# A change to a kernel

A Trainium2 kernel in Tile. Each change is traced through the code before it is run; then its result is given, and at the end why.

## The inputs

From the reference program:

~~~python
D_MODEL = 1024
BATCH = 1
SEQ = 1024
DEPTH = 2
CTX_LEN = 256
GRID_W = 64
ROPE_BASE = 10000.0
NORM_EPS = 1e-6
NEG_INF = -1e30
A_HEADS = 8
A_KV_HEADS = 2
A_HEAD_DIM = 64
A_WIDTH = A_HEADS * A_HEAD_DIM
A_KV_WIDTH = A_KV_HEADS * A_HEAD_DIM
WINDOW = 128
A_BLOCK = 128
B_GROUPS = 8
B_WIDTH = D_MODEL // 2
B_GROUP_DIM = B_WIDTH // B_GROUPS
CHUNK = 128
EVEN_MIX = A_WIDTH + B_WIDTH
EVEN_SPLITS = [A_WIDTH, A_WIDTH + A_KV_WIDTH, A_WIDTH + 2 * A_KV_WIDTH,
               A_WIDTH + 2 * A_KV_WIDTH + B_WIDTH, A_WIDTH + 2 * A_KV_WIDTH + 2 * B_WIDTH]
EVEN_IN = A_WIDTH + 2 * A_KV_WIDTH + 2 * B_WIDTH + EVEN_MIX
C_HEADS = 16
C_NOPE = 64
C_ROPE = 32
C_V = 64
Q_RANK = 256
KV_RANK = 128
C_WIDTH = C_HEADS * C_V
ODD_SPLITS = [Q_RANK, Q_RANK + KV_RANK, Q_RANK + KV_RANK + C_ROPE]
ODD_IN = Q_RANK + KV_RANK + C_ROPE + C_WIDTH
Q_BLOCK = 128
N_EVEN = (DEPTH + 1) // 2
N_ODD = DEPTH // 2
kernel_name = 'hybrid_dit_window_gmlp_mla'
_drawn_inputs = setup_inputs
def setup_inputs(seed: int = 0) -> dict:
    key = jax.random.key(seed)
    ks = jax.random.split(key, 24)
    f32 = jnp.float32
    def nrm(k, shape, s=1.0):
        return jax.random.normal(k, shape, f32) * s
    def w(k, shape, fan_in, g=1.0):
        return nrm(k, shape, g * fan_in ** -0.5)
    def gain(k, shape):
        return 1.0 + nrm(k, shape, 0.05)
    return {
        'x': nrm(ks[0], (BATCH, SEQ, D_MODEL)),
        'c': nrm(ks[1], (BATCH, D_MODEL)),
        'ctx': nrm(ks[2], (BATCH, CTX_LEN, D_MODEL)),
        'c_ctx': nrm(ks[3], (D_MODEL,)),
        'norm_g': gain(ks[4], (DEPTH, D_MODEL)),
        'w_ada': w(ks[5], (DEPTH, D_MODEL, 3 * D_MODEL), D_MODEL, 0.5),
        'b_ada': nrm(ks[6], (DEPTH, 3 * D_MODEL), 0.02),
        'w_in0': w(ks[7], (N_EVEN, D_MODEL, EVEN_IN), D_MODEL),
        'sink0': nrm(ks[8], (N_EVEN, A_HEADS), 0.5),
        'gm_ln_g': gain(ks[9], (N_EVEN, B_WIDTH)),
        'gm_ln_b': nrm(ks[10], (N_EVEN, B_WIDTH), 0.02),
        'gm_ws': w(ks[11], (N_EVEN, B_GROUPS, CHUNK, CHUNK), CHUNK),
        'gm_bs': 1.0 + nrm(ks[12], (N_EVEN, B_GROUPS, CHUNK), 0.02),
        'w_out0': w(ks[13], (N_EVEN, EVEN_MIX, D_MODEL), EVEN_MIX),
        'w_in1': w(ks[14], (N_ODD, D_MODEL, ODD_IN), D_MODEL),
        'q_norm': gain(ks[15], (N_ODD, Q_RANK)),
        'w_qb': w(ks[16], (N_ODD, Q_RANK, C_HEADS * (C_NOPE + C_ROPE)), Q_RANK),
        'kv_norm': gain(ks[17], (N_ODD, KV_RANK)),
        'w_kvb': w(ks[18], (N_ODD, KV_RANK, C_HEADS * (C_NOPE + C_V)), KV_RANK),
        'w_out1': w(ks[19], (N_ODD, C_WIDTH, D_MODEL), C_WIDTH),
        'final_g': gain(ks[20], (D_MODEL,)),
    }
def setup_inputs(seed=0):
    import zlib
    import numpy as np
    out = dict(_drawn_inputs(seed))
    spreads = {}
    factors = {'ctx': 6.076,
     'norm_g': 4.853,
     'b_ada': 4.366,
     'sink0': 8.0,
     'gm_ln_g': 8.0,
     'gm_ln_b': 8.0,
     'gm_bs': 8.0,
     'q_norm': 8.0,
     'w_qb': 3.225,
     'kv_norm': 8.0}
    for name, (base, spread) in spreads.items():
        noise = np.random.default_rng([zlib.crc32(name.encode()), seed]).standard_normal(out[name].shape)
        drawn = base * np.exp(spread * noise) if base else spread * noise
        out[name] = __import__('jax').numpy.asarray(drawn.astype(out[name].dtype))
    for name, factor in factors.items():
        out[name] = (out[name] * factor).astype(out[name].dtype)
    return out
~~~

## The kernel

This version passes the check below. Parts that the changes do not touch are left out, as marked.

~~~python
from contextlib import ExitStack
import concourse.bass as bass
import concourse.tile as tile
from concourse import mybir
from concourse.masks import make_identity
F32 = mybir.dt.float32
F32R = mybir.dt.float32r
BF16 = mybir.dt.bfloat16
AF = mybir.ActivationFunctionType
ALU = mybir.AluOpType
AX = mybir.AxisListType
PSUM = bass.MemoryType.PSUM
DRAM = bass.MemoryType.DRAM
P = 128
D = 1024
KC = D // P
TL = 1024
TC = 256
T = TL + TC
NT = T // P
NTL = TL // P
GROUPS = [(0, 512), (512, 512), (1024, 256)]
EPS = 1e-6
NEG = -1e30
# ... lines 25 to 30 stand in the diff
ORDER0 = 'S0 D Q S1 M D S2 A1 S3 D A2 P HV HG S4 D U A3 X I F'.split()
WAIT = 4
LOS = 'VVVVVGVV'
class Kernel:
    def __init__(self, tc, ins, out):
        self.tc = tc
        self.nc = tc.nc
        self.i = ins
        self.out = out
        self.n = 0
        self.loads = []
    def nm(self, s):
        self.n += 1
        return f"{s}_{self.n}"
    def pool(self, es, name, bufs=1, **kw):
        return es.enter_context(self.tc.tile_pool(name=name, bufs=bufs, **kw))
    def t(self, pool, shape, dt, tag, bufs=None):
        kw = {} if bufs is None else {"bufs": bufs}
        return pool.tile(shape, dt, tag=tag, name=self.nm(tag), **kw)
    def psum(self, tag, bufs=1):
        return self.t(self.ps, [P, 512], F32, tag, bufs=bufs)
    def wide(self):
        self.nwide += 1
        return self.psum(("tm", "acc")[self.nwide % 2]), self.psum("b", 2)
    def bank(self):
        return self.psum("s", 4)
    def hi(self, eng, hi, src):
        nc = self.nc
        if eng == "A":
            nc.scalar.copy(hi, src)
        elif eng == "V":
            nc.vector.tensor_copy(hi, src)
        else:
            nc.gpsimd.tensor_copy(hi, src)
    def lo(self, eng, lo, src, hi):
        e = self.nc.vector if eng == "V" else self.nc.gpsimd
        e.tensor_tensor(lo, src, hi.bitcast(F32), op=ALU.subtract)
    def mm3(self, out, ah, al, bh, bl, start, stop):
        mm = self.nc.tensor.matmul
        mm(out, lhsT=ah, rhs=bh, start=start, stop=False)
        mm(out, lhsT=ah, rhs=bl, start=False, stop=False)
        mm(out, lhsT=al, rhs=bh, start=False, stop=stop)
    def rstd(self, v, n):
        nc = self.nc
        r = self.t(self.small, [P, n], F32, "rs_r", bufs=4)
        w = self.t(self.small, [P, n], F32, "rs_w", bufs=4)
        nc.gpsimd.tensor_tensor(r, v, self.mhalf[:, 0:n], op=ALU.pow)
        nc.vector.tensor_tensor(w, r, r, op=ALU.mult)
        nc.vector.tensor_tensor(w, w, v, op=ALU.mult)
        nc.vector.tensor_scalar(w, w, -0.5, 1.5, op0=ALU.mult, op1=ALU.add)
        nc.vector.tensor_tensor(r, r, w, op=ALU.mult)
        return r
    def rms(self, ss, n, width):
        v = self.t(self.small, [P, n], F32, "rs_v", bufs=4)
        self.nc.vector.tensor_scalar(v, ss, 1.0 / width, EPS, op0=ALU.mult, op1=ALU.add)
        return self.rstd(v, n)
    def load(self, out, src):
        ins = self.nc.sync.dma_start(out, src)
        for prev in self.loads[-2:]:
            self.tc.add_manual_dep(ins.ins, prev.name,
                                   mybir.DependencyInfo(mybir.DependencyClass.NoSync, mybir.DependencyReason.DATA),
                                   reason="load order")
        self.loads.append(ins.ins)
        return ins
    def raw(self, src, shape, load=None):
        r = self.t(self.rawp, [P, D], F32, "raw", bufs=2)
# ... lines 97 to 102 left out
        (load or self.nc.sync.dma_start)(v, src)
        return v
    def wblock(self, pool, src, kc=KC, eng=("A", "G"), load=None, bufs=4):
        return self.wsplit(pool, self.raw(src, [P, kc, P], load), kc, eng, bufs)
    def wsplit(self, pool, raw, kc=KC, eng=("A", "G"), bufs=4):
        step = min(4, kc)
        out = []
        for k in range(0, kc, step):
            h = self.t(pool, [P, step, P], F32R, "w_hi", bufs=bufs)
            l = self.t(pool, [P, step, P], F32R, "w_lo", bufs=bufs)
            self.hi(eng[0], h, raw[:, k:k + step])
            self.lo(eng[1], l, raw[:, k:k + step], h)
            out += [(h[:, j], l[:, j]) for j in range(step)]
        return out
    def project(self, w, xh, xl, g0, gn):
        ps = self.bank()[:, 0:gn]
        for _ in self.project_steps(ps, w, xh, xl, g0, gn, len(w)):
            pass
        return ps
    def project_steps(self, ps, w, xh, xl, g0, gn, step):
        for k, (wh, wl) in enumerate(w):
            self.mm3(ps, wh, wl, xh[:, k, g0:g0 + gn], xl[:, k, g0:g0 + gn], k == 0, k == len(w) - 1)
            if k % step == step - 1 and k < len(w) - 1:
                yield
    def silu2(self, out, ps):
        nc = self.nc
        nc.scalar.activation(out, ps, AF.Tanh, scale=0.5)
        nc.vector.scalar_tensor_tensor(out, out, 1.0, ps, op0=ALU.add, op1=ALU.mult)
    def run(self):
        nc = self.nc
        with ExitStack() as es:
            self.cp = cp = self.pool(es, "const")
# ... lines 135 to 137 left out
            self.small = self.pool(es, "small", bufs=2)
            self.rawp = self.pool(es, "raws")
            self.ident = cp.tile([P, P], F32, name="ident")
            make_identity(nc, self.ident)
            self.ones = cp.tile([P, 64], F32, name="ones")
            nc.vector.memset(self.ones, 1.0)
            self.identb = cp.tile([P, P], BF16, name="identb")
            nc.vector.tensor_copy(self.identb, self.ident)
            self.mhalf = cp.tile([P, 16], F32, name="mhalf")
            nc.vector.memset(self.mhalf, -0.5)
            self.m_prev = cp.tile([P, P], BF16, name="m_prev")
            self.m_next = cp.tile([P, P], BF16, name="m_next")
# ... lines 150 to 153 left out
            self.q_d = dr.tile([512, T], F32, name="q_d")
            self.u_d = dr.tile([512, T], F32, name="u_d")
            self.y_d = dr.tile([D, T], F32, name="y_d")
            self.ga_d = dr.tile([512, T], F32, name="ga_d")
            self.s0_d = dr.tile([NT, 2, 2, 2, P], F32, name="s0_d")
            self.r0_d = dr.tile([NT, 2, 2, 2, P], F32, name="r0_d")
            self.c_d = dr.tile([D, TL], F32, name="c_d")
            self.x1_d = dr.tile([TL, D], F32, name="x1_d")
            self.g1_d = dr.tile([D, TL], F32, name="g1_d")
            self.pe_d = dr.tile([512, TL], F32, name="pe_d")
            self.s_d = dr.tile([8, 2, TL], F32, name="s_d")
            self.r_d = dr.tile([8, 2, TL], F32, name="r_d")
            self.gate_d = dr.tile([4, 2, 512], F32, name="gate_d")
            self.aT = [cp.tile([P, 2, KC], F32, name=f"aT{l}") for l in range(2)]
            self.sT = [cp.tile([P, 2, KC], F32, name=f"sT{l}") for l in range(2)]
            self.layer0_in()
            self.layer0_out()
            self.layer1_in()
# ... lines 172 to 204 stand in the diff
        tp = ps
        for j in range(4):
            nc.tensor.transpose(tp[:, j * P:(j + 1) * P], at[:, j * P:(j + 1) * P], self.ident)
        ad = self.t(self.wap, [P, 4, 4, 2], F32, "ad", bufs=1)
        nc.vector.tensor_copy(ad, tp.rearrange("p (j g q) -> p j g q", j=4, g=4)[:, :, :, 0:2])
# ... lines 210 to 218 stand in the diff
            self.nc.sync.dma_start(g[:, h], self.gate_d[2 * layer + h, r].partition_broadcast(P))
        return g
    def layer0_in(self):
        nc, i = self.nc, self.i
        es_h = ExitStack()
        hp = self.pool(es_h, "hT0")
        hh = hp.tile([P, KC, T], F32R, name="h0h")
# ... lines 226 to 350 stand in the diff
        es_m = ExitStack()
        mp = self.pool(es_m, "mp", bufs=2, side="right")
        vwh = mp.tile([P, KC, 640], F32R, name="vwh", bufs=1)
        vwl = mp.tile([P, KC, 640], F32R, name="vwl", bufs=1)
        wsT = mp.tile([P, 8, P], F32, name="wsT", bufs=1)
        lng = mp.tile([P, 512], F32, name="lng", bufs=1)
        lnb = mp.tile([P, 512], F32, name="lnb", bufs=1)
        bsb = mp.tile([P, 4, P], F32, name="bsb", bufs=1)
        nc.sync.dma_start(wsT, i["wsT"])
        nc.sync.dma_start(lng, i["ln_g"].partition_broadcast(P))
        nc.sync.dma_start(lnb, i["ln_b"].partition_broadcast(P))
        for hf in range(2):
            nc.sync.dma_start(bsb[64 * hf:64 * hf + 64], i["bs"][hf].partition_broadcast(64))
        for j in range(4):
            w = self.wblock(wp, i["w0"][j])
            for g0, gn in GROUPS:
                ps = self.project(w, hh, hl, g0, gn)
                nc.scalar.activation(sg[:, j, g0:g0 + gn], ps, AF.Gelu)
            for k in range(2 * j, 2 * j + 2):
                raw = self.raw(i["wv"][k], [P, 640])
                self.hi("A", vwh[:, k], raw)
                self.lo("V", vwl[:, k], raw, vwh[:, k])
        def spatial(t, z):
            tp = self.bank()
# ... lines 375 to 378 left out
            nc.vector.tensor_tensor(tv, tv, bsb, op=ALU.add)
            u = sg[:, :, t * P:(t + 1) * P]
            nc.vector.tensor_tensor(u, u, tv, op=ALU.mult)
            nc.sync.dma_start(self.u_d[:, t * P:(t + 1) * P].rearrange("(a p) c -> p a c", p=P), u)
        wa0 = self.wblock(wp, i["w0"][13])
        prev = None
        for t in range(NT):
            ps = self.wide()
            for hf in range(2):
                for k in range(KC):
                    self.mm3(ps[hf][:, 0:320], hh[:, k, t * P:(t + 1) * P],
                             hl[:, k, t * P:(t + 1) * P], vwh[:, k, hf * 320:(hf + 1) * 320],
                             vwl[:, k, hf * 320:(hf + 1) * 320], k == 0, k == KC - 1)
            nc.vector.tensor_copy(self.vt[:, t], ps[0][:, 0:P])
# ... lines 393 to 395 left out
            st = self.t(self.small, [P, nc.vector.BN_STATS_DIM], F32, "bnst")
            nc.vector.bn_stats(st, z)
            mv = self.t(self.small, [P, 2], F32, "bnmv")
            nc.vector.bn_aggr(mv, st)
            v = self.t(self.small, [P, 1], F32, "lnv")
            nc.vector.tensor_scalar_add(v, mv[:, 1:2], EPS)
            r = self.rstd(v, 1)
            nc.vector.tensor_scalar(z, z, mv[:, 0:1], r[:, 0:1], op0=ALU.subtract, op1=ALU.mult)
            nc.gpsimd.tensor_tensor(z, z, lng, op=ALU.mult)
            nc.gpsimd.tensor_tensor(z, z, lnb, op=ALU.add)
# ... lines 406 to 408 left out
        wa1 = self.wblock(wp, i["w0"][14])
        first = [self.project(wa0, hh, hl, *GROUPS[0])]
        spatial(*prev)
        first += [self.project(wa0, hh, hl, g0, gn) for g0, gn in GROUPS[1:]]
        es_m.close()
        es_b.close()
        ap = self.pool(self.es_at, "attA", bufs=2, side="right")
        es_g = ExitStack()
        gp = self.pool(es_g, "gp", bufs=2, side="right")
        bank = lambda: self.psum("b", 2)
        order = [(0, "a"), (1, "a"), (0, "b"), (2, "a"), (1, "b"), (3, "a"), (2, "b"), (3, "b")]
        blocks = [wa0, wa1]
        def gate(n):
# ... lines 422 to 426 left out
            for g0, gn in GROUPS:
# ... lines 428 to 439 left out
                dst = self.y_d[512 + j * P:512 + (j + 1) * P] if kind == "b" else self.ga_d[j * P:(j + 1) * P]
# ... lines 441 to 460 left out
    def load_wo(self):
# ... lines 462 to 468 left out
        raws = []
        def fetch():
            n = len(raws)
            if n < KC:
                r = self.t(self.o0, [P, D], F32, "x", bufs=3) if n % 5 < 3 else self.t(self.rawp, [P, D], F32, "raw", bufs=2)
                self.load(r, self.i["w_out0"][order[n] * P:(order[n] + 1) * P, :])
                raws.append(r)
# ... lines 476 to 484 left out
    def attention0(self, ap):
        nc, i = self.nc, self.i
        scale = 64 ** -0.5
        W = 4 * P
        mm = nc.tensor.matmul
        raw = ap.tile([P, 8], F32, name="sink", bufs=1)
# ... lines 491 to 511 left out
        def scores(n, j):
            qt, kv = units[n]
            kh, kl = self.kk[kv]
# ... lines 515 to 642 left out
    def layer0_out(self):
# ... lines 644 to 646 left out
        def front(t):
# ... lines 648 to 668 left out
            for h in range(2):
                cols = slice(h * 512, (h + 1) * 512)
# ... lines 671 to 674 left out
            ss = self.t(self.small, [P, 2], F32, "ss1")
            for h in range(2):
                cols = slice(h * 512, (h + 1) * 512)
# ... lines 678 to 684 left out
        def back(t, x, ss):
            r = self.rms(ss[:, 0:1], 1, D)
            rr = 0 if t < NTL else 1
            nc.vector.tensor_scalar_mul(x, x, r[:, 0:1])
            for c0 in range(0, KC, 4):
                tp = self.bank()
                hf = self.t(op, [P, 4, P], F32, "hf")
                for c in range(c0, c0 + 4):
                    nc.tensor.transpose(tp[:, (c % 4) * P:(c % 4 + 1) * P], x[:, c * P:(c + 1) * P], self.ident)
                for c in range(c0, c0 + 4):
                    nc.scalar.activation(hf[:, c % 4], tp[:, (c % 4) * P:(c % 4 + 1) * P], AF.Identity,
                                         bias=self.sT[1][:, rr, c:c + 1], scale=self.aT[1][:, rr, c:c + 1])
                dh = self.h1h[:, c0:c0 + 4, t * P:(t + 1) * P]
                self.hi("V", dh, hf)
                self.lo("G", self.h1l[:, c0:c0 + 4, t * P:(t + 1) * P], hf, dh)
        prev = None
        for t in range(NT):
            cur = (t, *front(t))
            if t == 0:
                self.es_at.close()
                self.es_h1 = ExitStack()
                hp = self.pool(self.es_h1, "hT1", side="right")
                self.h1h = hp.tile([P, KC, T], F32R, name="h1h")
                self.h1l = hp.tile([P, KC, T], F32R, name="h1l")
                self.g1p = self.pool(self.es_h1, "g1a", side="right")
            if t == NT - 3:
                w = self.wblock(self.g1p, i["w1g"][0], eng=("A", "V"), bufs=2)
            back(*prev) if prev else None
            prev = cur
        self.gate1(0, w, GROUPS[0], self.o0)
        back(*prev)
        self.w1first = w
        self.es_o0.close()
        self.es_wo.close()
    def gate1(self, j, w, group, pool):
        g0, gn = group
        ps = self.project(w, self.h1h, self.h1l, g0, gn)
        if pool is self.o0:
            gg = self.t(pool, [P, KC, P], F32, "yf").rearrange("p k c -> p (k c)")[:, 0:gn]
        elif pool is self.rawp:
            gg = self.t(pool, [P, D], F32, "raw", bufs=2)[:, 0:gn]
# ... lines 726 to 729 left out
    def layer1_in(self):
        nc, i = self.nc, self.i
        self.es_l1 = ExitStack()
        lp = self.pool(self.es_l1, "lat")
        self.qnh = lp.tile([P, 2, TL], F32R, name="qnh")
        self.qnl = lp.tile([P, 2, TL], F32R, name="qnl")
        self.kvh = lp.tile([P, T], F32R, name="kvh")
        self.kvl = lp.tile([P, T], F32R, name="kvl")
        self.pk = lp.tile([P, T], F32, name="pk")
        qn = lp.tile([P, 2], F32, name="qn")
        kn = lp.tile([P, 1], F32, name="kn")
        gp = self.pool(self.es_h1, "g1", bufs=2, side="right")
        es_r = ExitStack()
        rp = self.pool(es_r, "r1", bufs=2, side="right")
        cct = rp.tile([P, TL], F32, name="cct", bufs=1)
        sct = rp.tile([P, TL], F32, name="sct", bufs=1)
        def gates(js):
            for j in js:
                w = self.wblock(gp, i["w1g"][j])
                for group in GROUPS[:2]:
                    self.gate1(j, w, group, gp if j < 7 else self.rawp)
        self.gate1(0, self.w1first, GROUPS[1], gp)
        gates([1])
        es = ExitStack()
        ip = self.pool(es, "in1", bufs=2)
        wh = ip.tile([P, KC, 416], F32R, name="w1h", bufs=1)
        wl = ip.tile([P, KC, 416], F32R, name="w1l", bufs=1)
        for k in range(KC):
            raw = self.raw(i["w1a"][k * P:(k + 1) * P, 0:416], [P, 416])
            self.hi("A", wh[:, k], raw)
            self.lo("V", wl[:, k], raw, wh[:, k])
        nc.sync.dma_start(cct, i["cc"])
        nc.sync.dma_start(sct, i["sc"])
        nc.sync.dma_start(qn, i["qnT"])
        nc.sync.dma_start(kn, i["kvnT"])
        swap = [k ^ 8 for k in range(32)]
        def transposes(g0, gn, toks):
            n = gn // P
            srcs = ([(0, P), (P, 2 * P)] if g0 < TL else []) + [(256, 384), (320, 416)]
            for a, b in srcs:
                m = b - a
                tp = self.bank()
                for j in range(n):
                    nc.tensor.transpose(tp[:m, j * P:(j + 1) * P], toks[j][:, a:b], self.ident)
                cols = slice(g0, g0 + gn)
                f = self.t(ip, [P, 512], F32, "f1")
                if a < 256:
                    c = a // P
                    nc.scalar.mul(f[:, :gn], tp[:, :gn], qn[:, c:c + 1])
                    self.hi("V", self.qnh[:, c, cols], f[:, :gn])
                    self.lo("V", self.qnl[:, c, cols], f[:, :gn], self.qnh[:, c, cols])
                elif a == 256:
                    nc.scalar.mul(f[:, :gn], tp[:, :gn], kn[:, 0:1])
                    self.hi("V", self.kvh[:, cols], f[:, :gn])
                    self.lo("V", self.kvl[:, cols], f[:, :gn], self.kvh[:, cols])
                else:
                    r = slice(64, 96)
                    pk = self.pk[r, cols]
                    nc.scalar.copy(pk, tp[r, :gn])
                    if g0 < TL:
                        nc.vector.stream_shuffle(f[r, :gn], pk, swap)
                        nc.vector.tensor_tensor(pk, pk, cct[r, cols], op=ALU.mult)
                        nc.vector.tensor_tensor(f[r, :gn], f[r, :gn], sct[r, cols], op=ALU.mult)
                        nc.vector.tensor_tensor(pk, pk, f[r, :gn], op=ALU.add)
        prev = None
        for g0, gn in GROUPS:
            toks = []
            c0 = 0 if g0 < TL else 160
            for j in range(gn // P):
                t0 = g0 + j * P
                ps = self.bank()
# ... lines 801 to 807 stand in the diff
                junk = self.t(ip, [P, 256], F32, "junk", bufs=1)
                if g0 < TL:
                    nc.scalar.activation(junk, tok[:, 0:256], AF.Square, accum_out=ss[:, 0:1])
                    nc.vector.tensor_scalar(v[:, 0:1], ss[:, 0:1], 1.0 / 256, EPS, op0=ALU.mult, op1=ALU.add)
                else:
                    nc.vector.memset(v[:, 0:1], 1.0)
                nc.scalar.activation(junk[:, 0:P], tok[:, 256:384], AF.Square, accum_out=ss[:, 1:2])
                nc.vector.tensor_scalar(v[:, 1:2], ss[:, 1:2], 1.0 / 128, EPS, op0=ALU.mult, op1=ALU.add)
                r = self.rstd(v, 2)
                if g0 < TL:
                    nc.vector.tensor_scalar_mul(tok[:, 0:256], tok[:, 0:256], r[:, 0:1])
                nc.vector.tensor_scalar_mul(tok[:, 256:384], tok[:, 256:384], r[:, 1:2])
                toks.append(tok)
            if prev:
                transposes(*prev)
            prev = (g0, gn, toks)
        gates([2])
        transposes(*prev)
        es.close()
        def rope(g):
            w = self.wblock(gp, i["wq_p"][g], kc=2, eng=("V", "G"))
            for g0, gn in GROUPS[:2]:
                ps = self.project(w, self.qnh, self.qnl, g0, gn)
                c = slice(g0, g0 + gn)
                qp = self.t(rp, [P, 512], F32, "qp")
                nc.scalar.copy(qp, ps)
                sh = self.t(rp, [P, 512], F32, "qsh")
                nc.vector.stream_shuffle(sh, qp, swap)
                nc.gpsimd.tensor_tensor(qp, qp, cct[:, c], op=ALU.mult)
                nc.vector.tensor_tensor(sh, sh, sct[:, c], op=ALU.mult)
                nc.gpsimd.tensor_tensor(qp, qp, sh, op=ALU.add)
# ... lines 839 to 844 left out
        es_r.close()
# ... lines 846 to 849 left out
        self.es_h1.close()
    def open_attention1(self):
        nc = self.nc
        self.es_c1 = ExitStack()
        k1 = self.pool(self.es_c1, "c1keep")
        self.kring = [[(k1.tile([P, T], F32R, name=f"kh0{e}"), k1.tile([P, T], F32R, name=f"kl0{e}"))
                       for e in range(2)]]
        self.vpool = [k1]
        self.es_c1t = ExitStack()
# ... lines 859 to 861 left out
    def kpe(self, par, heads=range(2)):
        for kh, kl in [self.kring[par][e] for e in heads]:
            self.hi("A", kh[64:96], self.pk[64:96])
            self.lo("V", kl[64:96], self.pk[64:96], kh[64:96])
# ... lines 866 to 870 left out
    QG = 256
    def prep_v(self, g):
        nc, i, c1 = self.nc, self.i, self.c1
        cols = slice(g * 256, (g + 1) * 256)
        raw = self.raw(i["wkv_v"][:, cols], [P, 256])
# ... lines 876 to 878 left out
        self.hi("A", wvh, raw)
        self.lo("V", wvl, raw, wvh)
# ... lines 881 to 892 left out
    def prep_pair(self, hp):
        nc, i, c1 = self.nc, self.i, self.c1
        raws = (self.raw(i["wkv_k"][:, hp * P:(hp + 1) * P].unsqueeze(1), [P, 1, P]), self.raw(i["wq_n"][hp], [P, 2, P]))
# ... lines 896 to 901 left out
        for g0, gn in GROUPS:
# ... lines 903 to 905 left out
            src = [ps[64 * e:64 * e + 64] for e in range(2)]
# ... lines 907 to 911 left out
    def prep_q(self, hp, qg):
        nc = self.nc
        pool = self.qpool[qg % len(self.qpool)]
        cols = slice(qg * self.QG, (qg + 1) * self.QG)
        pe = self.t(self.c1, [P, 2, self.QG], F32, "pe", bufs=2)
        nc.sync.dma_start(pe[64:96], self.pe_d[64 * hp:64 * hp + 64, cols].rearrange("(e p) c -> p e c", e=2))
        tp = self.bank()
# ... lines 919 to 924 left out
        src = [tp[64 * e:64 * e + 64, 0:self.QG] for e in range(2)]
# ... lines 926 to 933 left out
    def layer1_attention(self):
        nc, i = self.nc, self.i
        scale = 96 ** -0.5
        QG = self.QG
        self.es_c2 = ExitStack()
        self.k2 = k2 = self.pool(self.es_c2, "c2keep", side="right")
        self.kring.append([(k2.tile([P, T], F32R, name=f"kh1{e}"), k2.tile([P, T], F32R, name=f"kl1{e}"))
# ... lines 941 to 948 left out
        self.bank = lambda: self.psum("b", 2)
# ... lines 950 to 1016 left out
        def gated(m):
            hp, qg, _ = units[2 * m]
            acc = accs.pop(m)
            rows, cols = slice(hp * P, (hp + 1) * P), slice(qg * QG, (qg + 1) * QG)
# ... lines 1021 to 1037 left out
        K, V = (0, 1, 3, 5, 8, 9, 11, 13), (2, 4, 6, 8, 10, 12)
# ... lines 1039 to 1119 left out
    def load_wo1(self, k, half):
# ... lines 1121 to 1133 left out
        cols = slice(half * 512, (half + 1) * 512)
# ... lines 1135 to 1159 left out
    def layer1_out(self):
        nc, i = self.nc, self.i
        ORDER = (0, 1, 2, 5, 6, 3, 4, 7)
        def project(yh, yl, widths=(512, 512)):
            out, c = [], 0
            for w in widths:
                ps = self.psum("s", 4)[:, 0:w]
                for n, k in enumerate(ORDER):
                    wh, wl = (x[:, c:c + w] for x in self.wo1[k])
                    self.mm3(ps, yh[:, k], yl[:, k], wh, wl, n == 0, n == KC - 1)
                out.append(ps)
                c += w
            return out
        def values(y):
# ... lines 1174 to 1176 left out
            nc.vector.tensor_tensor(yf, yf, rt, op=ALU.mult)
            self.hi("A", yh, yf)
            self.lo("V", yl, yf, yh)
            return yh, yl
        ps = project(*self.yhl[0])
        self.es_c2t.close()
        es = ExitStack()
        op = self.pool(es, "out1", bufs=2)
        fg = op.tile([P, D], F32, name="fg", bufs=1)
        gate = self.gate_tile(op, 1, 0)
        yhl, y = self.yhl[1], self.y_load(op, 2)
        for t in range(NTL):
            x = self.t(op, [P, D], F32, "x", bufs=2)
# ... lines 1190 to 1196 left out
            ss = self.t(self.small, [P, 4], F32, "ss1")
            o = self.t(op, [P, D], F32, "o", bufs=2)
            last = t == NTL - 1
            pieces, c = [], 0
            for v in ps:
                pieces.append((v, slice(c, c + v.shape[1])))
                c += v.shape[1]
            for h, (v, cols) in enumerate(pieces):
                gv = gate.rearrange("p a b -> p (a b)")[:, cols]
                nc.vector.tensor_tensor(v, v, gv, op=ALU.mult)
                nc.vector.tensor_tensor(x[:, cols], x[:, cols], v, op=ALU.add)
                nc.scalar.activation(v, x[:, cols], AF.Square, accum_out=ss[:, h:h + 1])
                if last:
                    nc.vector.tensor_tensor(x[:, cols], x[:, cols], fg[:, cols], op=ALU.mult)
                    if h == 1:
                        nc.vector.tensor_tensor(ss[:, 0:1], ss[:, 0:1], ss[:, 1:2], op=ALU.add)
                        nc.vector.tensor_scalar(ss[:, 0:1], ss[:, 0:1], 1.0 / D, EPS, op0=ALU.mult, op1=ALU.add)
            if last:
                nc.vector.scalar_tensor_tensor(ss[:, 0:1], ss[:, 2:3], 1.0 / D, ss[:, 0:1], op0=ALU.mult, op1=ALU.add)
                r = self.rstd(ss[:, 0:1], 1)
                c = LASTC
                nc.vector.tensor_scalar_mul(o[:, 0:c], x[:, 0:c], r[:, 0:1])
                nc.scalar.mul(o[:, c:D], x[:, c:D], r[:, 0:1])
                nc.sync.dma_start(self.out[t * P:(t + 1) * P, 0:c], o[:, 0:c])
                nc.scalar.dma_start(self.out[t * P:(t + 1) * P, c:D], o[:, c:D])
            else:
                nc.vector.tensor_tensor(ss[:, 0:1], ss[:, 0:1], ss[:, 1:2], op=ALU.add)
                r = self.rms(ss[:, 0:1], 1, D)
                nc.vector.scalar_tensor_tensor(o, x, r[:, 0:1], fg, op0=ALU.mult, op1=ALU.mult)
                nc.sync.dma_start(self.out[t * P:(t + 1) * P, :], o)
                ps = project(*yhl, (512, 256, 256) if t == NTL - 2 else (512, 512))
        es.close()
        self.es_c2.close()
        self.es_wx.close()
        self.es_c1.close()
        self.es_l1.close()
def _layout(inputs):
    import numpy as np
    g = {k: np.asarray(v) for k, v in inputs.items()}
    a = {}
    a["xs"] = np.concatenate([g["x"][0], g["ctx"][0]], axis=0)
    col = lambda v: v.reshape(KC, P).T
# ... lines 1239 to 1247 stand in the diff
    blk = lambda m, s, kc: m[:, s:s + P].reshape(kc, P, P).transpose(1, 0, 2)
    a["w0"] = np.stack([blk(w, s, KC) for s in starts])
    a["wv"] = np.concatenate([w[:, 640:768], w[:, 1280:1792]], axis=1).reshape(KC, P, 640)
    a["wsT"] = g["gm_ws"][0].transpose(2, 0, 1)
    a["ln_g"] = g["gm_ln_g"][0]
    a["ln_b"] = g["gm_ln_b"][0]
    a["bs"] = g["gm_bs"][0].reshape(4, 2, P).transpose(1, 0, 2)
    a["sink"] = g["sink0"][0]
    a["w_out0"] = g["w_out0"][0]
    w = g["w_in1"][0]
    a["w1a"] = w[:, 0:416]
    a["w1g"] = np.stack([blk(w, 416 + 128 * j, KC) for j in range(8)])
    a["qnT"] = g["q_norm"][0].reshape(2, P).T
    a["kvnT"] = g["kv_norm"][0].reshape(1, P).T
    w = g["w_qb"][0].reshape(256, 16, 96)
    wn = w[:, :, 0:64].reshape(256, 1024)
    wp = w[:, :, 64:96].reshape(256, 512)
    a["wq_n"] = np.stack([blk(wn, 128 * j, 2) for j in range(8)])
    a["wq_p"] = np.stack([blk(wp, 128 * j, 2) for j in range(4)])
    w = g["w_kvb"][0].reshape(128, 16, 128)
    a["wkv_k"] = w[:, :, 0:64].reshape(128, 1024)
    a["wkv_v"] = w[:, :, 64:128].reshape(128, 1024)
    a["w_out1"] = g["w_out1"][0]
    a["final_g"] = g["final_g"]
    tok = np.arange(TL)
    pos = np.stack([tok // 64, tok % 64]).astype(np.float32)
    for names, hd in ((("ca", "sa"), 64), (("cc", "sc"), 32)):
        half = hd // 4
        dim = np.arange(P) % hd
        inv = (10000.0 ** (-np.arange(half, dtype=np.float32) / np.float32(half))).astype(np.float32)
        ang = pos[dim // (2 * half)] * inv[dim % half][:, None]
        sign = np.where(dim % (2 * half) < half, -1.0, 1.0).astype(np.float32)[:, None]
        a[names[0]] = np.cos(ang).astype(np.float32)
        a[names[1]] = (np.sin(ang) * sign).astype(np.float32)
    return {k: np.ascontiguousarray(v, dtype=np.float32) for k, v in a.items()}
def kernel(**inputs):
    import numpy as np
# ... lines 1285 to 1291 left out
    out = nc.dram_tensor("out_0_dram", (TL, D), F32, kind="ExternalOutput").ap()
# ... lines 1293 to 1295 left out
    return r.results[0]["out_0_dram"].reshape(1, TL, D)
~~~

## The check

Each version is built for the chip and then run in the instruction-level simulator with its race detector on. The run must end, and the outputs must be finite and agree with the reference within bounds. A version can fail by a data race, a semaphore race, a deadlock, NaN or inf, wrong values, a read of memory that it has not written, or a refusal by the build. The simulator fills memory that was never written with NaN and refuses most reads of bytes that still belong to an earlier tile. Tile gives a tile its slot at its first write; tiles of one tag take their slots in the order in which the code first writes them, while other ready work may be reordered; a deadlock over slots is found when the kernel is built.

## Change 1, to the kernel above

~~~diff
--- before.py
+++ after.py
@@ -25,6 +25,7 @@
 PTS = 5
 RATE = 1.07
 PRE = 3
+XB = 6
 LASTC = 512
 ORDER1 = 'S0 S2 M U X2 R G S4 P X4 Y T6 T8 T4 T2 T0 S6 S8 X6 X8 E6 E4 E0 H F B A0 A1'.split()
 KPE = {3: [0], 5: [1]}
@@ -172,33 +173,53 @@
             self.layer1_attention()
             self.layer1_out()
     def ada_setup(self, load):
-        nc, i, cp = self.nc, self.i, self.cp
-        cc = cp.tile([P, KC, 2], F32, name="cc")
+        nc, i = self.nc, self.i
+        cc = self.wap.tile([P, KC, 2], F32, name="cc", bufs=1)
         load(cc, i["ccT"])
-        self.ng = cp.tile([P, 2, KC], F32, name="ng")
+        self.ng = self.cp.tile([P, 2, KC], F32, name="ng")
         load(self.ng, i["ngT"])
-        self.bt = self.wap.tile([P, 3, 512], F32, name="bt", bufs=1)
+        self.badaT = self.wap.tile([P, 2, KC], F32, name="badaT", bufs=1)
+        load(self.badaT, i["badaT"])
+        nc.vector.tensor_scalar_add(self.badaT[:, 1], self.badaT[:, 1], 1.0)
+        self.bt = self.wap.tile([P, 2, 512], F32, name="bt", bufs=1)
         nc.gpsimd.memset(self.bt, 0.0)
-        self.cs = cp.tile([P, KC, 32], F32, name="cs")
+        self.cs = self.wap.tile([P, KC, 32], F32, name="cs", bufs=1)
         nc.vector.memset(self.cs, 0.0)
-        th = cp.tile([P, KC, 2], F32, name="cth")
+        th = self.wap.tile([P, KC, 2], F32, name="cth", bufs=1)
         nc.scalar.activation(th, cc, AF.Tanh, scale=0.5)
         nc.vector.tensor_scalar(th, th, 0.5, 0.5, op0=ALU.mult, op1=ALU.add)
         nc.vector.tensor_tensor(self.cs[:, :, 0:2], th, cc, op=ALU.mult)
-    def ada_step(self, bank, k, ps, load=None):
-        nc, i = self.nc, self.i
+        self.sel = self.wap.tile([P, 32], F32, name="sel", bufs=1)
+        nc.vector.reduce_sum(self.sel, self.ident.rearrange("p (g r) -> p r g", g=4), axis=AX.X)
+    def ada_load(self, src):
+        wa = self.t(self.wap, [P, 2 * D], F32, "wa")
+        self.load(wa, src)
+        return wa
+    def ada_chunk(self, c, wa):
+        nc = self.nc
+        w = wa.rearrange("p (k c) -> p k c", k=KC)
+        ps = self.psum("b", 2)
+        for k in range(KC):
+            g = k % 4
+            nc.tensor.matmul(ps[32 * g:32 * g + 32, 0:256], lhsT=self.cs[:, k, :], rhs=w[:, k],
+                             start=k < 4, stop=k >= 4)
+        at = self.t(self.wap, [P, 512], F32, "at", bufs=1)[:, 0:256]
+        nc.vector.tensor_copy(at, ps[:, 0:256])
         for h in range(2):
-            wa = self.t(self.wap, [P, D], F32, "wa")
-            layer, c0 = (bank, h * D) if bank < 2 else (h, 2 * D)
-            (load or nc.sync.dma_start)(wa, i["w_ada"][layer, k * P:(k + 1) * P, c0:c0 + D])
-            for g in (2 * h, 2 * h + 1):
-                nc.tensor.matmul(ps[32 * g:32 * g + 32, 0:512], lhsT=self.cs[:, k, :],
-                                 rhs=wa[:, (g % 2) * 512:(g % 2 + 1) * 512], start=k == 0, stop=k == KC - 1)
+            nc.tensor.matmul(ps[:, 256 + 2 * h:258 + 2 * h], lhsT=at[:, h * P:(h + 1) * P], rhs=self.sel[:, 0:2],
+                             start=True, stop=True)
+        nc.vector.tensor_scalar(self.aT[0][:, :, c], ps[:, 258:260], self.badaT[:, 1, c:c + 1], self.ng[:, 0, c:c + 1],
+                                op0=ALU.add, op1=ALU.mult)
+        nc.vector.tensor_scalar_add(self.sT[0][:, :, c], ps[:, 256:258], self.badaT[:, 0, c:c + 1])
+    def ada_step(self, k, ps, wa):
+        for g in range(4):
+            self.nc.tensor.matmul(ps[32 * g:32 * g + 32, 0:512], lhsT=self.cs[:, k, :],
+                                  rhs=wa[:, g * 512:(g + 1) * 512], start=k == 0, stop=k == KC - 1)
     def ada_end(self, bank, ps):
         nc = self.nc
         at = self.t(self.wap, [P, 512], F32, "at", bufs=1)
         nc.vector.tensor_tensor(at, ps[:, 0:512], self.bt[:, bank], op=ALU.add)
-        if bank == 2:
+        if bank == 1:
             for g in range(4):
                 nc.sync.dma_start(self.gate_d[g], at[32 * g:32 * g + 2, :])
             return
@@ -210,9 +231,9 @@
         for r in range(2):
             v = lambda a: a.rearrange("p (g j) -> p g j", g=2)
             w = lambda s: ad[:, :, s:s + 2, r].rearrange("p j g -> p g j")
-            nc.vector.scalar_tensor_tensor(v(self.aT[bank][:, r]), w(2), 1.0, v(self.ng[:, bank]),
+            nc.vector.scalar_tensor_tensor(v(self.aT[1][:, r]), w(2), 1.0, v(self.ng[:, 1]),
                                            op0=ALU.add, op1=ALU.mult)
-            nc.vector.tensor_copy(v(self.sT[bank][:, r]), w(0))
+            nc.vector.tensor_copy(v(self.sT[1][:, r]), w(0))
     def gate_tile(self, pool, layer, r):
         g = self.t(pool, [P, 2, 512], F32, "gate_bc", bufs=1)
         for h in range(2):
@@ -226,125 +247,141 @@
         hl = hp.tile([P, KC, T], F32R, name="h0l")
         wp = self.pool(es_h, "w0")
         es_a = ExitStack()
-        self.wap = self.pool(es_a, "wa", bufs=5)
+        self.wap = self.pool(es_a, "wa", bufs=2)
         self.es_at = ExitStack()
         kp = self.pool(self.es_at, "kv0", side="right")
-        self.vt = kp.tile([P, NT, P], F32, name="vt")
         self.kk = [[kp.tile([P, T], F32R, name=f"k{a}{b}") for a in "hl"] for b in range(2)]
         es_p = ExitStack()
         xp = self.pool(es_p, "xp", bufs=4, side="right")
         load_ = self.load
         self.ada_setup(load_)
-        def load(g0, gn):
+        def xload(g0, gn):
             xs = []
             for j in range(gn // P):
-                x = self.t(xp, [P, D], F32, "x", bufs=5)
+                x = self.t(xp, [P, D], F32, "x", bufs=XB)
                 load_(x, i["xs"][g0 + j * P:g0 + (j + 1) * P, :])
                 xs.append(x)
             return xs
         def norm(xs):
-            n = len(xs)
-            ss = self.t(self.small, [P, 4], F32, "ss")
-            for j, x in enumerate(xs):
+            for x in xs:
+                ss = self.t(self.small, [P, 1], F32, "ss", bufs=4)
                 junk = self.t(xp, [P, D], BF16, "junk", bufs=1)
-                nc.scalar.activation(junk, x, AF.Square, accum_out=ss[:, j:j + 1])
-            r = self.rms(ss[:, 0:n], n, D)
-            for j in range(n):
-                nc.vector.tensor_scalar_mul(xs[j], xs[j], r[:, j:j + 1])
-        def flip(xs, c, tp):
+                nc.scalar.activation(junk, x, AF.Square, accum_out=ss)
+                r = self.rms(ss, 1, D)
+                nc.vector.tensor_scalar_mul(x, x, r[:, 0:1])
+        def modulated(xs, group, c):
+            g0, gn = group
+            tp = self.psum(("tm", "acc")[c % 2])[:, :gn]
             for j, x in enumerate(xs):
                 nc.tensor.transpose(tp[:, j * P:(j + 1) * P], x[:, c * P:(c + 1) * P], self.ident)
-            return tp
-        def modulate(g0, gn, c, tp):
             rr = 0 if g0 < TL else 1
-            hf = self.t(xp, [P, 512], F32, "hf", bufs=3)
-            nc.scalar.activation(hf[:, :gn], tp[:, :gn], AF.Identity,
-                                 bias=self.sT[0][:, rr, c:c + 1], scale=self.aT[0][:, rr, c:c + 1])
-            self.hi("V", hh[:, c, g0:g0 + gn], hf[:, :gn])
-            self.lo("V" if c % 2 else "G", hl[:, c, g0:g0 + gn], hf[:, :gn], hh[:, c, g0:g0 + gn])
-        es_r = ExitStack()
-        xs = [load(*GROUPS[0])]
-        aps = self.bank()
-        for k in range(KC):
-            if k == 6:
-                ws = [self.wblock(wp, i["w0"][8 + j], eng=("A", "G"), load=load_) for j in range(2)]
-            if k == 4:
-                for g in range(4):
-                    load_(self.bt[32 * g:32 * g + 2], i["bada"][g])
-            if k == 1:
-                norm(xs[0])
-                tps = {}
-                for c in range(4):
-                    if c % 2 == 0:
-                        wd = self.wide()
-                    tps[c] = flip(xs[0], c, wd[c % 2])
-                for c in range(4, KC):
-                    tps[c] = flip(xs[0], c, self.bank())
-                    if c == 4:
-                        held = self.t(xp, [P, 512], F32, "hf", bufs=3)
-                        nc.scalar.copy(held, tps[c])
-                        tps[c] = held
-            self.ada_step(0, k, aps, load_)
-        self.ada_end(0, aps)
-        for c in (4, 0, 1, 2, 3, 5, 6, 7):
-            modulate(*GROUPS[0], c, tps[c])
-        xs.append(load(*GROUPS[1]))
-        rp = self.pool(es_r, "rp", bufs=2, side="right")
+            hf = self.t(xp, [P, 512], F32, "hf", bufs=3)[:, :gn]
+            nc.scalar.activation(hf, tp, AF.Identity, bias=self.sT[0][:, rr, c:c + 1], scale=self.aT[0][:, rr, c:c + 1])
+            self.hi("V", hh[:, c, g0:g0 + gn], hf)
+            self.lo("V" if c % 2 else "G", hl[:, c, g0:g0 + gn], hf, hh[:, c, g0:g0 + gn])
+        swap = [(k + 16) % 32 for k in range(32)]
+        rp = self.pool(es_p, "rp", bufs=3, side="right")
         ca = rp.tile([P, TL], F32, name="ca", bufs=1)
         sa = rp.tile([P, TL], F32, name="sa", bufs=1)
-        load_(ca, i["ca"])
-        load_(sa, i["sa"])
-        xs.append(load(*GROUPS[2]))
-        swap = [(k + 16) % 32 for k in range(32)]
-        def qk(w, dst, g0, gn):
-            ps = self.project(w, hh, hl, g0, gn)
-            d = dst[:, g0:g0 + gn]
-            nc.scalar.copy(d, ps)
+        def chunk(ps, w, c, group):
+            g0, gn = group
+            self.mm3(ps[:, :gn], *w[c], hh[:, c, g0:g0 + gn], hl[:, c, g0:g0 + gn], c == 0, c == KC - 1)
+        def rotated(j, ps, group):
+            g0, gn = group
+            cols = slice(g0, g0 + gn)
+            d = self.t(rp, [P, 512], F32, "qk")[:, :gn]
+            nc.scalar.copy(d, ps[:, :gn])
             if g0 < TL:
-                sh = self.t(xp, [P, 512], F32, "hf", bufs=3)
+                sh = self.t(xp, [P, 512], F32, "hf", bufs=3)[:, :gn]
                 nc.vector.stream_shuffle(sh, d, swap)
-                nc.gpsimd.tensor_tensor(d, d, ca[:, g0:g0 + gn], op=ALU.mult)
-                nc.vector.tensor_tensor(sh, sh, sa[:, g0:g0 + gn], op=ALU.mult)
+                nc.gpsimd.tensor_tensor(d, d, ca[:, cols], op=ALU.mult)
+                nc.vector.tensor_tensor(sh, sh, sa[:, cols], op=ALU.mult)
                 nc.vector.tensor_tensor(d, d, sh, op=ALU.add)
-        ada = [(b, k) for b in (1, 2) for k in range(KC)]
+            if j > 0:
+                nc.sync.dma_start(self.q_d[(j - 1) * P:j * P, cols], d)
+                return
+            for b in range(2):
+                r, o = slice(64 * b, 64 * b + 64), slice(64 - 64 * b, 128 - 64 * b)
+                kh, kl = self.kk[b]
+                self.hi("A", kh[r, cols], d[r])
+                self.lo("V", kl[r, cols], d[r], kh[r, cols])
+                nc.vector.tensor_copy(kh[o, cols], kh[r, cols].bitcast(F32))
+                nc.vector.tensor_copy(kl[o, cols], kl[r, cols].bitcast(F32))
+        def weights(j):
+            pool, bufs = (self.wap, 2) if j == 2 else (wp, 4)
+            return self.wblock(pool, i["w0"][8 + j], eng=("A", "G"), load=load_, bufs=bufs)
+        ada = [(b, k) for b in range(2) for k in range(KC)]
+        fetched = []
+        def fetch(n):
+            while len(fetched) < n and len(fetched) < len(ada):
+                b, k = ada[len(fetched)]
+                fetched.append(self.ada_load(i["w_ada1" if b == 0 else "w_adag"][k]))
+        self.ada_done = 0
         def ada_steps(n):
             for _ in range(n):
-                if not ada:
+                if self.ada_done == len(ada):
                     return
-                b, k = ada.pop(0)
+                b, k = ada[self.ada_done]
                 if k == 0:
-                    self.ada_ps = self.bank()
-                self.ada_step(b, k, self.ada_ps)
+                    self.ada_ps = self.psum("b", 2)
+                fetch(self.ada_done + 2)
+                self.ada_step(k, self.ada_ps, fetched[self.ada_done])
+                self.ada_done += 1
                 if k == KC - 1:
                     self.ada_end(b, self.ada_ps)
-        dst = [self.t(rp, [P, T], F32, "qk") for j in range(2)]
-        for n, (g0, gn) in enumerate(GROUPS):
-            for j in range(2):
-                qk(ws[j], dst[j], g0, gn)
-            if n < 2:
-                norm(xs[n + 1])
+        xs = [xload(*GROUPS[0])]
+        wa = [self.ada_load(i["w_ada0"][0])]
+        ws = [weights(0)]
+        wa.append(self.ada_load(i["w_ada0"][1]))
+        norm(xs[0])
+        ps = [self.bank() for j in range(3)]
+        lag = (1, 2, 3)
+        for c in range(KC + 3):
+            if c < KC:
+                self.ada_chunk(c, wa[c])
+                modulated(xs[0], GROUPS[0], c)
+                if c < 2:
+                    ws.append(weights(c + 1))
+                if c + 2 < KC:
+                    wa.append(self.ada_load(i["w_ada0"][c + 2]))
+                elif c == KC - 2:
+                    load_(ca, i["ca"])
+                    load_(sa, i["sa"])
+                    xs.append(xload(*GROUPS[1]))
+            for j in range(3):
+                if 0 <= c - lag[j] < KC:
+                    chunk(ps[j], ws[j], c - lag[j], GROUPS[0])
+                    if c - lag[j] == KC - 1:
+                        rotated(j, ps[j], GROUPS[0])
+        for g in range(4):
+            load_(self.bt[32 * g:32 * g + 2], i["bada"][g])
+        for g in (1, 2):
+            norm(xs[g])
+            ps = [self.bank() for j in range(3)]
+            for c in range(KC + 1):
+                if c < KC:
+                    modulated(xs[g], GROUPS[g], c)
+                for j in range(3):
+                    if c > 0:
+                        chunk(ps[j], ws[j], c - 1, GROUPS[g])
+                if c == 0 and g == 1:
+                    xs.append(xload(*GROUPS[2]))
+                if c % 2 == 1 and g == 1 or c == 1:
+                    ada_steps(1)
+            for j in range(3):
+                rotated(j, ps[j], GROUPS[g])
+        for j in range(3, 5):
+            w = weights(j)
+            for group in GROUPS:
+                ps = self.bank()
                 for c in range(KC):
-                    modulate(*GROUPS[n + 1], c, flip(xs[n + 1], c, self.bank()))
-            else:
-                ada_steps(2)
-        for b in range(2):
-            r, o = slice(64 * b, 64 * b + 64), slice(64 - 64 * b, 128 - 64 * b)
-            kh, kl = self.kk[b]
-            self.hi("A", kh[r], dst[0][r])
-            self.lo("V", kl[r], dst[0][r], kh[r])
-            nc.vector.tensor_copy(kh[o], kh[r].bitcast(F32))
-            nc.vector.tensor_copy(kl[o], kl[r].bitcast(F32))
-        nc.sync.dma_start(self.q_d[0:P, :], dst[1])
-        for j in range(1, 4):
-            w = self.wblock(wp, i["w0"][9 + j], eng=("A", "G"))
-            d = self.t(rp, [P, T], F32, "qk")
-            for g0, gn in GROUPS:
-                qk(w, d, g0, gn)
-                ada_steps(2 if g0 < TL else 1)
-            nc.sync.dma_start(self.q_d[j * P:(j + 1) * P, :], d)
-        es_r.close()
+                    chunk(ps, w, c, group)
+                rotated(j, ps, group)
+                ada_steps(2 if group[0] < TL else 1)
+        ada_steps(16)
         es_p.close()
         es_a.close()
+        self.vt = self.pool(self.es_at, "v0", side="right").tile([P, NT, P], F32, name="vt")
         es_b = ExitStack()
         bp = self.pool(es_b, "bp", side="right")
         sg = bp.tile([P, 4, T], F32, name="sg")
@@ -801,7 +838,7 @@
                 for k in range(KC):
                     self.mm3(ps[:, c0:416], self.h1h[:, k, t0:t0 + P], self.h1l[:, k, t0:t0 + P],
                              wh[:, k, c0:416], wl[:, k, c0:416], k == 0, k == KC - 1)
-                tok = self.t(ip, [P, 416], F32, "tok", bufs=6)
+                tok = self.t(ip, [P, 416], F32, "tok")
                 nc.scalar.copy(tok[:, c0:416], ps[:, c0:416])
                 ss = self.t(self.small, [P, 2], F32, "ss2")
                 v = self.t(self.small, [P, 2], F32, "v2")
@@ -1239,9 +1276,13 @@
     a["ccT"] = np.stack([col(g["c"][0]), col(g["c_ctx"])], axis=-1)
     a["ngT"] = np.stack([col(g["norm_g"][0]), col(g["norm_g"][1])], axis=1)
     b = g["b_ada"].reshape(2, 6, 512)
-    banks = [[b[0, j] for j in range(4)], [b[1, j] for j in range(4)], [b[0, 4], b[0, 5], b[1, 4], b[1, 5]]]
+    a["badaT"] = np.stack([col(g["b_ada"][0, 0:D]), col(g["b_ada"][0, D:2 * D])], axis=1)
+    banks = [[b[1, j] for j in range(4)], [b[0, 4], b[0, 5], b[1, 4], b[1, 5]]]
     a["bada"] = np.stack([np.stack([np.stack([rows[j] for rows in banks])] * 2) for j in range(4)])
-    a["w_ada"] = g["w_ada"]
+    w = g["w_ada"]
+    a["w_ada0"] = w[0, :, 0:2 * D].reshape(KC, P, 2, KC, P).transpose(3, 1, 0, 2, 4).reshape(KC, P, 2 * D)
+    a["w_ada1"] = w[1, :, 0:2 * D].reshape(KC, P, 2 * D)
+    a["w_adag"] = np.concatenate([w[0, :, 2 * D:], w[1, :, 2 * D:]], axis=1).reshape(KC, P, 2 * D)
     w = g["w_in0"][0]
     starts = ([768 + 128 * j for j in range(4)] + [1792 + 512 + 128 * j for j in range(4)] + [512]
               + [128 * j for j in range(4)] + [1792 + 128 * j for j in range(4)])
~~~

### Trace

1. The hunks in the diff's order.
 a. `XB = 6`: slots of tag `x`.
 b. `ada_setup`: `cc`, `cs`, `th` move to `self.wap`; `badaT` and `sel` are new; `bt` goes from 3 to 2 banks.
 c. `ada_load` and `ada_chunk` are new (tags `wa` of 2 D columns, `at`, PSUM tag `b`); `ada_step` takes a loaded tile.
 d. `ada_end`: bank 1 is now the gates; `aT[1]`, `sT[1]` come from bank 0.
 e. `layer0_in`: pools `wa` and `rp` resized, `vt` moved to `v0`, per-chunk modulation with three lagged projections, K and Q split per group.
 f. `layer1_in`: `tok` loses `bufs=6`.
 g. `_layout`: `badaT`, new `banks`, `w_ada0`, `w_ada1`, `w_adag`.

2. Does each new name have a writer before its first read? `badaT` is loaded and its half 1 raised by 1.0 before `ada_chunk`. `sel` is a reduction of `self.ident`, made earlier in `run`. `aT[0][:, :, c]` and `sT[0][:, :, c]` are written in `ada_chunk(c, ...)`, which the code places before `modulated(xs[0], GROUPS[0], c)`. `bt` is zeroed, then rows `32 * g` to `32 * g + 1` are loaded before the first `ada_steps`. All have writers.

3. Does the arithmetic of `ada_chunk` hold? `w_ada0[c]` is laid out [p, k, half, column], so `w[:, k]` is 256 columns: shift then scale for chunk c. For k = 0..3, `start=True` goes to quadrant k; for k = 4..7 the same quadrants accumulate. The Trainium skill's PSUM page gives one zero region per bank and quadrant, so the four starts do not clear one another. `sel[p, r]` is 1 where p mod 32 = r, so the matmul with `sel[:, 0:2]` sums the four partial rows. The second of these matmuls clears written bits over the bank but not data, so columns 256:258 survive. The result is (scale + b + 1) times `ng` in `aT`, and shift + b in `sT`. Orientation [partition, r] matches `aT[0][:, rr, c:c + 1]`. `sel` and `at` are in SBUF and the output in PSUM, which is legal.

4. Does `ada_end` still match its banks? Bank 0 rows are `b[1, 0..3]`, and `w_ada1` has shift and scale of layer 1 in four pieces of 512. `w_adag` holds layer 0's gate, then layer 1's, matching `b[0,4], b[0,5], b[1,4], b[1,5]` and `gate_d[2 * layer + h]`. The sixteen pairs all run: `ada_steps(16)` drains the rest. This agrees.

5. Space around `layer0_in`. Per partition after: `hh`/`hl` 81920, `w0` 16384, `wa` 16384 + 8192 (third weight block) + 4096 + 2048 + about 1472 = 32192, `kk` 20480, `xp` 24576 + 2048 + 6144 = 32768, `rp` 8192 + 6144 = 14336, raws 8192. That is 206272. Before, the same pools came to 208000, with `cc`, `cs` and `th` in `const` besides. The total falls, so the space that fitted still fits.

6. Slots in the new layer 0 loop. PSUM tag `s` holds three accumulators out of four. `modulated` alternates `tm` and `acc`, and each is released by its activation. `ada_chunk` uses `b` with 2 slots. `wa` for c + 2 waits on chunk c, already in the code before the load. The `xload` for group 1 needs slots for x4..x7: x4 and x5 are free, x6 and x7 wait for x0 and x1, whose last readers are the transposes of c = 7; those need `wa[7]`, loaded at c = 5, ahead of this load. No circle. `weights(2)` takes two tiles per tag in `wap`, which has bufs 2; `weights(3)` reuses slots of `ws[0]` and `ws[1]`, read out by then.

7. `rotated` for K and Q. `q_d` is written per group with the same rows. For K, `kh[o]` is copied from `kh[r]` per column slice, over all three groups, so `kk` is whole. `vt` is taken after `es_p.close()`, and its first printed write is in the later `t` loop.

8. The `tok` hunk. `tok = self.t(ip, [P, 416], F32, "tok")`: in `t`, `bufs is None` gives no keyword, so the pool's count applies, `ip = self.pool(es, "in1", bufs=2)`. How many live tiles does the code keep? `toks.append(tok)` collects four in group 0, and `transposes(*prev)` reads them only after the loop body of group 1. So tok0..tok7 all have first writes in the code before the first reading transpose of tok0. Could the scheduler move those transposes forward and free tok0 early?

9. Following that by hand. tok0 and tok1 fill both slots. tok2's first write, `nc.scalar.copy(tok[:, c0:416], ps[:, c0:416])`, needs tok0 released, hence all its readers done: the transposes of `toks[0]` for four column ranges, written to `tp = self.bank()`. `bank` is `self.psum("s", 4)`, the tag that the projection `ps` tiles share. Tiles of one tag are first written in code order, so the first `tp` comes after ps0..ps7.

10. The `s` slots: ps0 and ps1 are released by their copies into tok0 and tok1. ps2 is read only by the copy into tok2, which waits. ps3 likewise waits for tok1's slot or behind tok2. ps4 and ps5 take the last two of four banks, and their copies need tok4 and tok5, later in the tag. ps6 now needs a bank: ps2 to ps5 hold all four. So ps6 waits for ps2, ps2 for the copy to tok2, that copy for tok0, tok0 for its transposes into `tp`, and the first `tp` for ps6 and ps7 to be written before it. This is a closed circle.

11. Is the circle also present with 6 slots? Then tok0..tok5 fit, so ps0..ps5 are released, and ps6 and ps7 hold two banks while the copies to tok6 and tok7 wait. Two banks remain for `tp`; the transposes of group 0 run through them, free tok0..tok3, and tok6 and tok7 proceed. So 6 was enough, and 2 is not. Even without the bank order, one `tp` needs all of `toks[0..3]` before its evacuation; the banks alone already settle it.

12. Weighing. The layer 0 rewrite closes at each place examined: values, names, slots and space. The `tok` ring closes a cycle that depends on no schedule, since reordering cannot put `tp` ahead of the earlier first writes of tag `s`. It is found when the kernel is built, ahead of any run, so later faults cannot come first. The forecast is a deadlock over the slots of `tok` and `s` in `layer1_in`.

Verdict before the run: it deadlocks (chance of passing: 3 in 100).

### Result

The version deadlocked.

~~~text
DeadlockException: Deadlock detected!
Tile w_hi_1048_6772 (needed by I-6774, InstTensorCopy from kernel.py::63) is waiting for a slot of tag 'w_hi' of pool 'g1' (bufs=4); all of that tag's slots are held by w_hi_1026_6623, w_hi_1028_6627, w_hi_1039_6704, w_hi_1041_6708.
Tile tok_954_6230 (needed by I-6231, InstTensorCopy from kernel.py::842) is waiting for a slot of tag 'tok' of pool 'in1' (bufs=2); all of that tag's slots are held by tok_940_6144, tok_947_6187.
Tile raw_1065_6842 (needed by I-6843, InstDMACopy from kernel.py::104) is waiting for a slot of tag 'raw' of pool 'raws' (bufs=2); all of that tag's slots are held by raw_1047_6770, raw_1056_6806.
Tile s_981_6377 (needed by I-6378, InstMatmult from kernel.py::71) is waiting for a slot of tag 's' of pool 'ps' (bufs=4); all of that tag's slots are held by s_953_6205, s_960_6248, s_967_6291, s_974_6334.
If the tiles on a line above must be live at the same time, raise bufs= for their tag or give some of them another tag.
  line 1334, in kernel: with tile.TileContext(nc, schedule_with_timeline_sim=True) as tc:
~~~

## Trying a fix

Steps 8 to 10 found it: tok_954 waits behind tok_940 and tok_947 (`bufs=2`), and s_981 behind s_953, s_960, s_967 and s_974. `tok` must again hold six tiles. That line is the fault, and step 11 gives the count.

~~~diff
--- before.py
+++ after.py
@@ -839,5 +839,5 @@
                     self.mm3(ps[:, c0:416], self.h1h[:, k, t0:t0 + P], self.h1l[:, k, t0:t0 + P],
                              wh[:, k, c0:416], wl[:, k, c0:416], k == 0, k == KC - 1)
-                tok = self.t(ip, [P, 416], F32, "tok")
+                tok = self.t(ip, [P, 416], F32, "tok", bufs=6)
                 nc.scalar.copy(tok[:, c0:416], ps[:, c0:416])
                 ss = self.t(self.small, [P, 2], F32, "ss2")
~~~

With six slots the copies of ps0 to ps5 complete, ps6 and ps7 hold two banks, and the transposes of group 0 get the other two. The four extra slots cost 6656 bytes per partition, which fitted before the change, and `const` has since lost `cc`, `cs` and `th`. The remaining risk is a wrong value or a race in the layer 0 rewrite, which the build failure kept from running; its layout and order agree on reading. Chance of passing: 88 in 100.

The patched version passed the check.

The pass confirms that the `tok` count is the fault. It also lets the layer 0 rewrite run through the simulator; the patched version was not run on a chip. The patch cures the fault for the check and gives up only the saving of four slots. The try's "must again hold six tiles" is too strong: by step 11's count, five would leave one bank for `tp` (not run).

## Why change 1 failed

The deciding rule, from the code and Tile's slot order, is that a ring must hold enough tiles for the first release to be reached: the producers' waiting PSUM tiles must leave a bank for the reader that comes later in the same tag.

On a chip. The build stops while the instructions are being ordered, so no program exists and nothing reaches a chip.

The trace in hindsight. The forecast of the trace was right. Steps 8 to 11 decided it, and steps 9 and 10 foresaw the holders on the `tok` and `s` lines of the message. One aside of step 6 is false: the transposes of `c = 7` do not need `wa[7]`. They read `x` and `ident` and wait for the one `acc` slot, which the activation of `c = 5`, and so `wa[5]`, releases. That load is also ahead of the `xload`, so the finding of no circle stands. The byte sums of step 5 recount to 206272 and 208000.

To carry over. When a change drops or lowers a `bufs=` argument, count the tiles of that tag that the code first writes before the first release. Where they outnumber the slots, check whether the waiting writes hold something that the releasing reader needs, as the waiting `ps` tiles here hold every bank of tag `s`. More tiles than slots is not by itself a fault: eight tiles pass through six slots in the patched version.
